# A change to a kernel

A Trainium2 kernel in raw Bass. Each change is traced through the code before it is run; then its result is given, and at the end why.

## The inputs

From the reference program:

~~~python
D_MODEL = 2048
BATCH = 1
SEQ = 512
DEPTH = 2
DEC_BATCH = 8
DEC_SEQ = 4
PAST_LEN = 2048
PAGE_SIZE = 128
WINDOW = 128
ATT_HEAD_DIM = 64
ATT_Q_HEADS = D_MODEL // ATT_HEAD_DIM
ATT_KV_HEADS = 8
ATT_GROUP = ATT_Q_HEADS // ATT_KV_HEADS
ATT_INNER = ATT_Q_HEADS * ATT_HEAD_DIM
ATT_KV_WIDTH = ATT_KV_HEADS * ATT_HEAD_DIM
ATT_BLOCK = WINDOW
ATT_IN_COLS = ATT_INNER + 2 * ATT_KV_WIDTH + ATT_INNER
M_HEADS = 8
M_DV = D_MODEL // M_HEADS
M_DK = M_DV // 2
M_QK_WIDTH = M_HEADS * M_DK
M_INNER = M_HEADS * M_DV
M_CHUNK = 64
M_IN_COLS = 2 * M_QK_WIDTH + 3 * M_INNER + 2 * M_HEADS
N_ATT_LAYERS = (DEPTH + 1) // 2
N_MLSTM_LAYERS = DEPTH // 2
NORM_EPS = 1e-6
kernel_name = "hybrid_swa_sink_mlstm_sandwich_adaln_step"
_drawn_inputs = setup_inputs
def setup_inputs(seed: int = 0) -> dict:
    key = jax.random.key(seed)
    ks = jax.random.split(key, 24)
    f32 = jnp.float32
    w_buf = min(WINDOW, PAST_LEN)
    nrm = lambda k, shape, s=1.0: (jax.random.normal(k, shape, f32) * s).astype(f32)
    b_if_i = nrm(ks[18], (N_MLSTM_LAYERS, M_HEADS), 0.1)
    b_if_f = jnp.broadcast_to(jnp.linspace(3.0, 6.0, M_HEADS, dtype=f32), (N_MLSTM_LAYERS, M_HEADS)) \
        + nrm(ks[19], (N_MLSTM_LAYERS, M_HEADS), 0.1)
    return {
        "x_prompt": nrm(ks[0], (BATCH, SEQ, D_MODEL)),
        "x_sample": nrm(ks[1], (DEC_BATCH, DEC_SEQ, D_MODEL)),
        "c_prompt": nrm(ks[2], (BATCH, D_MODEL)),
        "c_sample": nrm(ks[3], (DEC_BATCH, D_MODEL)),
        "cache_k": nrm(ks[4], (N_ATT_LAYERS, DEC_BATCH, w_buf, ATT_KV_HEADS, ATT_HEAD_DIM)),
        "cache_v": nrm(ks[5], (N_ATT_LAYERS, DEC_BATCH, w_buf, ATT_KV_HEADS, ATT_HEAD_DIM)),
        "state_C": nrm(ks[6], (N_MLSTM_LAYERS, DEC_BATCH, M_HEADS, M_DK, M_DV)),
        "state_n": nrm(ks[7], (N_MLSTM_LAYERS, DEC_BATCH, M_HEADS, M_DK)),
        "state_m": nrm(ks[8], (N_MLSTM_LAYERS, DEC_BATCH, M_HEADS)),
        "w_ada": nrm(ks[9], (DEPTH, D_MODEL, 3 * D_MODEL), 0.5 * D_MODEL ** -0.5),
        "b_ada": nrm(ks[10], (DEPTH, 3 * D_MODEL), 0.02),
        "g_pre": 1.0 + nrm(ks[11], (DEPTH, D_MODEL), 0.02),
        "g_post": 1.0 + nrm(ks[12], (DEPTH, D_MODEL), 0.02),
        "w_in_attn": nrm(ks[13], (N_ATT_LAYERS, D_MODEL, ATT_IN_COLS), D_MODEL ** -0.5),
        "sinks": nrm(ks[14], (N_ATT_LAYERS, ATT_Q_HEADS), 0.5),
        "w_out_attn": nrm(ks[15], (N_ATT_LAYERS, ATT_INNER, D_MODEL), ATT_INNER ** -0.5),
        "w_in_mlstm": nrm(ks[16], (N_MLSTM_LAYERS, D_MODEL, M_IN_COLS), D_MODEL ** -0.5),
        "b_if_mlstm": jnp.concatenate([b_if_i, b_if_f], axis=-1),
        "g_head_mlstm": 1.0 + nrm(ks[20], (N_MLSTM_LAYERS, M_HEADS, M_DV), 0.02),
        "w_out_mlstm": nrm(ks[17], (N_MLSTM_LAYERS, M_INNER, D_MODEL), M_INNER ** -0.5),
    }
def setup_inputs(seed=0):
    import zlib
    import numpy as np
    out = dict(_drawn_inputs(seed))
    spreads = {}
    factors = {'g_post': 5.008, 'g_head_mlstm': 8.0}
    for name, (base, spread) in spreads.items():
        noise = np.random.default_rng([zlib.crc32(name.encode()), seed]).standard_normal(out[name].shape)
        drawn = base * np.exp(spread * noise) if base else spread * noise
        out[name] = __import__('jax').numpy.asarray(drawn.astype(out[name].dtype))
    for name, factor in factors.items():
        out[name] = (out[name] * factor).astype(out[name].dtype)
    return out
~~~

## The kernel

This version passes the check below. Parts that the changes do not touch are left out, as marked.

~~~python
from contextlib import ExitStack
import numpy as np
import concourse.bass as bass
from concourse import mybir
F32 = mybir.dt.float32
F32R = mybir.dt.float32r
ALU = mybir.AluOpType
ACT = mybir.ActivationFunctionType
AX = mybir.AxisListType.X
ds = bass.ds
P = 128
D = 2048
KT = D // P
TP = 512
NB, ND = 8, 4
TS = NB * ND
T = TP + TS
HT = T // 2
NSEQ = 1 + NB
WIN = 128
QH, KVH, HD = 32, 8, 64
GR = 4
MH, DK, DV = 8, 128, 256
# ... lines 24 to 26 left out
OWNER = dict(A="d", Z="d", O="d", Q="a", K="a", V="a", Y="a", G="a")
L0P = "VQQQQK"
L0K = "ZZ" + L0P
L0Z = "Z" * 10
# ... lines 31 to 37 stand in the diff
    return {ph: sum(n * sum(size(k) for k in ks) for p, n, ks in PHASES[:i])
            for i, (ph, _, _) in enumerate(PHASES)}
UNITS = dict.fromkeys("ZOQKVYG", 1) | {"A": 0}
KINDS = {ph: ks for ph, _, ks in PHASES}
# ... lines 42 to 44 left out
FREED0 = {w: first_of(PHASES, lambda k, w=w: int(OWNER[k] == w)) for w in "ad"}
# ... lines 46 to 52 stand in the diff
SW = 4 * 512
MROWS = 105
C_ID, C_ONE, C_SLP, C_SLS, C_SEL = 0, 128, 256, 288, 296
C_OH, C_O3, C_SS = 305, 313, 337
C_FIX = C_SS + 2 * TS
# ... lines 58 to 69 left out
        for half in range(2):
# ... lines 71 to 105 left out
def offsets(sizes, at=0):
    out = {}
    for name, size in sizes:
        out[name] = (at, size)
        at += size
# ... lines 111 to 120 stand in the diff
              ("nsT", 64), ("nout", 72), ("cm", 128), ("sm", 32), ("bm", 10)])
SLOW = dict(allow_slow_non_contiguous=True)
def val(base, per, it, k=0):
    r, c = it
    n = base + c * per + k
    return n if r is None else r * per + n
# ... lines 127 to 130 left out
        self.eng, self.sem, self.base, self.k, self.it, self.per = eng, sem, 0, 0, (None, 0), 0
# ... lines 132 to 136 left out
        self.base, self.k, self.it, self.per = self.base + self.k, 0, (reg, 0), per
    def leave(self, iters):
        assert self.k == self.per, f"a loop body has {self.k} steps, not {self.per}"
        self.base, self.k, self.it, self.per = self.base + iters * self.per, 0, (None, 0), 0
def trunk(nc, x_prompt, x_sample, c_prompt, c_sample, cache_k, cache_v, state_C, state_n, state_m,
# ... lines 142 to 144 left out
    with ExitStack() as ctx:
        def sb(name, shape, dt=F32):
            return ctx.enter_context(nc.sbuf_tensor(name, shape, dt))
        def sem(name):
            return ctx.enter_context(nc.semaphore(name))
        h_hi = sb("h_hi", [P, KT, T], F32R)
        h_lo = sb("h_lo", [P, KT, T], F32R)
        obuf = sb("obuf", [P, KT, T])
        raw = [sb(f"raw{i}", [P, D]) for i in range(2)]
        w_hi = [sb(f"w_hi{i}", [P, D], F32R) for i in range(2)]
        w_lo = [sb(f"w_lo{i}", [P, D], F32R) for i in range(2)]
        cT = sb("cT", [P, KT * NSEQ + 32 - NSEQ])
        modT = sb("modT", [P, 96, NSEQ])
        misc = sb("misc", [P, T])
        gT = sb("gT", [P, 80])
        fix = sb("fix", [P, C_FIX])
        nsink = sb("nsink", [P, QH + 8])
        st = sb("st", [P, 40])
        warm = sb("warm", [P, 1])
        arena = sb("arena", [P, ARENA])
        PJ = ctx.enter_context(nc.psum_tensor("PJ", [P, 4, 512], F32))
        MX = ctx.enter_context(nc.psum_tensor("MX", [P, 4, 512], F32))
        def area(table, name):
            a, n = table[name]
            return arena[:, a:a + n]
        ident = fix[:, C_ID:C_ID + P]
        ones = fix[:, C_ONE:C_ONE + P]
        xw = area(XW, "x").rearrange("p (k t) -> p k t", k=KT)
# ... lines 173 to 178 stand in the diff
        u_raw = [area(UW, f"strip{i}") for i in range(RING)]
# ... lines 180 to 185 left out
        PTs, PTn = area(A0, "ckraw"), area(A0, "soft")[0:TS, 1056:1184]
        cv = area(A0, "cv").rearrange("p (b c) -> p b c", b=NB)
        ckT, ckS = area(A0, "ckT"), area(A0, "ckS")
# ... lines 189 to 197 stand in the diff
        vt1 = area(A1, "vtok").rearrange("p (c e) -> p c e", c=4)
# ... lines 199 to 201 left out
        ks, vs = ksv[:, 0:P], ksv[:, P:3 * P]
# ... lines 203 to 208 left out
        S = area(A1, "S").rearrange("p (c e) -> p c e", c=4)
# ... lines 210 to 238 left out
        a0_in = [sem(f"a0_in{i}") for i in range(4)]
        w_in = [sem("w_in0"), sem("w_in1")]
        hi_done = sem("hi_done")
        lo_done = sem("lo_done")
        w_used = sem("w_used")
        freed = {"a": sem("freed_a"), "d": sem("freed_d")}
# ... lines 245 to 248 left out
        mod_copied, mod_turned, bias_in = sem("mod_copied"), sem("mod_turned"), sem("bias_in")
        ct_rows, ct_ps, ct_ready = sem("ct_rows"), sem("ct_ps"), sem("ct_ready")
# ... lines 251 to 253 left out
        xt_done = sem("xt_done")
        xe_a, xe_d = sem("xe_a"), sem("xe_d")
        sq_made, sq_used = sem("sq_made"), sem("sq_used")
        ms_ready, rt_ready = sem("ms_ready"), sem("rt_ready")
# ... lines 258 to 262 left out
        xs_done = sem("xs_done")
        A_ready = sem("A_ready")
        hs_done, hs_hi, hs_ready = sem("hs_done"), sem("hs_hi"), sem("hs_ready")
        hh_hi = sem("hh_hi")
        h_ready = sem("h_ready")
# ... lines 268 to 275 left out
        ts_ready, pts_done, pvs_ready = sem("ts_ready"), sem("pts_done"), sem("pvs_ready")
        sc_ready, pmax_ready, pexp_ready, pn_ready = (sem("sc_ready"), sem("pmax_ready"),
# ... lines 278 to 284 stand in the diff
        tr1_ready, vt_done, wk_done, rb_done = sem("tr1_ready"), sem("vt_done"), sem("wk_done"), sem("rb_done")
# ... lines 286 to 316 left out
        def unit_no(ph, it, e, j=0):
            ks = KINDS[ph]
# ... lines 319 to 321 left out
        def slot_of(ph, e, j=0):
            return (UNIT0[ph] + sum(UNITS[k] for k in KINDS[ph][:e]) + j) % 2
        def pair_of(ph, e):
            return (ENTRY0[ph] + e) % 2
        def landed_at(ph, it, e, j=0):
            ks = KINDS[ph]
            per = sum(UNITS[k] for k in ks)
            at = UNIT0[ph] + sum(UNITS[k] for k in ks[:e]) + j - RAW0
            r, c = it
            n = 16 * ((at + c * per) // 2 + 1)
# ... lines 332 to 337 stand in the diff
            return ap.unsqueeze(3).broadcast_to([P, ap.shape[1], NB, ND])
# ... lines 339 to 343 left out
        def c_cols(k):
            return cT[:, NSEQ * k:NSEQ * k + 32]
# ... lines 346 to 352 left out
        def _(sp):
# ... lines 354 to 381 left out
            sp.wait_ge(c_in, 32)
# ... lines 383 to 395 stand in the diff
                for e in range(len(L0K)):
# ... lines 397 to 399 left out
            def out_units(ph, w, arena_free=()):
                load(ph, (None, 0), 0, 0, w[:, :, 0:P])
                def block(k, s, split):
                    before = fixed(sp, split)
                    sp.wait_ge(xt_done, 5)
# ... lines 405 to 451 left out
        def _(pool):
            bada = b_ada.rearrange("l n -> (l n)").unsqueeze(0)
            brow = misc[MROWS:MROWS + 1, 0:512]
# ... lines 455 to 461 stand in the diff
                if t < 4:
                    pool.dma_start(raw[t % 2][:, :], x_prompt[0, P * t:P * t + P, :]).then_inc(x_in[t % 2], 16)
# ... lines 464 to 472 stand in the diff
                            src = sinks.rearrange("o (m a l h) -> (o a l) m h", m=GR, a=2, l=2)[2 * a + bl]
                            p0 = 64 * a + 32 * bl
                            for h in range(2):
# ... lines 476 to 486 stand in the diff
            pool.dma_start(area(A0, "negs"), const[:, C_NEGS:C_NEGS + 1056]).then_inc(mask_in, 16)
# ... lines 488 to 574 left out
        @block.tensor
# ... lines 576 to 597 stand in the diff
                s, pair = slot_of(ph, e), pair_of(ph, e)
                se, v = freed_at(ph, it, e - 2)
                pe.wait_ge(se, v)
# ... lines 601 to 608 stand in the diff
                    hi = w_hi[s][:, P * k:P * k + P]
                    lo = w_lo[s][:, P * k:P * k + P]
                    for n, (w, h) in enumerate(((hi, h_hi), (hi, h_lo), (lo, h_hi))):
                        for f in range(2):
                            last = mm(PJ[:, 2 * pair + f, 0:HT], w, h[:, k, HT * f:HT * f + HT],
                                      start=(k == 0 and n == 0), stop=(k == KT - 1 and n == 2))
                    if k == KT - 1:
# ... lines 616 to 621 stand in the diff
            pe.wait_ge(ct_rows, 1)
            for k in range(KT):
                last = tr(MX[:, 3, NSEQ * k:NSEQ * k + NSEQ], c_rows[:, P * k:P * k + P], ident[0:NSEQ, 0:NSEQ])
            last.then_inc(ct_ps, 1)
            pe.wait_ge(ct_ready, 1)
            def turn_x(t):
                n = P if t < 4 else TS
                pe.wait_ge(x_in[t % 2], 16 * (t // 2 + 1))
                if t:
                    pe.wait_ge(xe_a, 2 * t)
                    pe.wait_ge(xe_d, 2 * t)
                else:
                    pe.wait_ge(g_ready, 1)
                for k in range(KT):
                    last = tr(MX[:, k // 4, n * (k % 4):n * (k % 4) + n], raw[t % 2][0:n, P * k:P * k + P],
                              ident[0:n, 0:n])
                last.then_inc(xt_done, 1)
# ... lines 639 to 645 left out
            it0 = (None, 0)
# ... lines 647 to 661 stand in the diff
                for c in range(4):
                    tr(MX[:, 0, P * c:P * c + P], vT[:, P * c:P * c + P], ident)
                tr(MX[:, 1, 0:P], kT[:, P + 384:P + 512], ident)
                tr(MX[0:TS, 1, P:2 * P], vT[:, TP:T], ident)
                tr(MX[0:TS, 1, 2 * P:3 * P], kT[:, P + TP:P + T], ident).then_inc(tv_ready, 1)
# ... lines 667 to 704 left out
            def scores(m, y):
                j, bp, _ = step(2 * y)
                if y:
                    pe.wait_ge(pmax_ready, val(0, 16, m, 2 * y))
                for bl in range(2):
                    b = 2 * bp + bl
                    for half in range(2):
                        hs = slice(64 * half, 64 * half + 64)
# ... lines 713 to 716 left out
            def p_turn(m, x):
                pe.wait_ge(pn_ready, val(0, 32, m, 2 * x + 2))
# ... lines 719 to 725 stand in the diff
                a = j // 2
                pe.wait_ge(pt_done, val(0, 16, m, 2 * y + 2))
                pe.wait_ge(om_done, val(1, OM, m, 2 * y + 4))
                for bl in range(2):
                    b = 2 * bp + bl
                    for kb in range(2):
                        if b == 0 and kb == 0:
                            continue
                        for half in range(2):
                            last = mm(MX[64 * half:64 * half + 64, 3, P * bl:P * bl + P],
                                      vtok[:, P * (b - 1 + kb) + 64 * a:P * (b - 1 + kb) + 64 * a + 64],
                                      PT[half][:, 256 * bl + P * kb:256 * bl + P * kb + P],
                                      start=(kb == 0 or b == 0), stop=(kb == 1))
                last.then_inc(pv_ready, 1)
            def attend(m, p):
# ... lines 741 to 746 left out
                if p in (4, 8):
# ... lines 748 to 771 stand in the diff
            def strip(landed, j):
                at = fixed(pe, landed)
                pe.wait_ge(ct_ready, 1)
# ... lines 775 to 937 left out
        def _(act):
# ... lines 939 to 953 left out
            def round_hi(ph, it, e, j=0):
                s = slot_of(ph, e, j)
                act.wait_ge(w_in[s], landed_at(ph, it, e, j))
                if not (ph == "l0p" and e < 2):
                    act.wait_ge(w_used, unit_no(ph, it, e, j - 1))
                if ph == "gate":
                    fn(w_hi[s][:, :].rearrange("p (k a n) -> p k a n", k=KT, n=32)[:, :, 0:2, 0:8],
                       raw[s][:, 0:KT * 16].rearrange("p (k a n) -> p k a n", k=KT, n=8),
                       ACT.Copy).then_inc(hi_done, 1)
                    return
                fn(w_hi[s][:, :], raw[s][:, :], ACT.Copy).then_inc(hi_done, 1)
            def mod_copy(n):
# ... lines 966 to 972 stand in the diff
                        act.wait_ge(x_ready, x_from + k + 1)
                    if base + k >= 2:
                        act.wait_ge(sq_used, base + k - 1)
                    fn(sqb[:, k % 2, :], xw[:, k, :], ACT.Square).then_inc(sq_made, 1)
            def root(n):
                fn(warm[:, 0:1], warm[:, 0:1], ACT.Sqrt)
# ... lines 979 to 987 stand in the diff
                        fn(h_hi[:, ds(r * 2 + i, 1), 0:TP].rearrange("p o t -> p (o t)"),
                           obuf[:, ds(r * 2 + i, 1), 0:TP].rearrange("p o t -> p (o t)"), ACT.Identity,
                           bias=modT[:, ds(r * 2 + (48 * l + i), 1), 0:1].rearrange("p a b -> p (a b)"))\
                            .then_inc(hh_hi, 1)
# ... lines 992 to 1018 stand in the diff
                    act.wait_ge(tv_ready, val(0, 1, m, 1))
                    act.wait_ge(kv_stored, val(32, 64, m))
                    fn(vtok, MX[:, 0, :], ACT.Copy).then_inc(tv_done, 1)
                    fn(kout, MX[:, 1, 0:P], ACT.Copy).then_inc(tv_done, 1)
                    fn(vks[0:TS, 0:P], MX[0:TS, 1, P:2 * P], ACT.Copy).then_inc(tv_done, 1)
                    fn(vks[0:TS, P:2 * P], MX[0:TS, 1, 2 * P:3 * P], ACT.Copy).then_inc(tv_done, 1)
                if p in (2, 5):
                    half = p // 3
                    act.wait_ge(smax_ready, val(0, 2, m, half + 1))
                    fn(SPs, SPs, ACT.Exp, bias=st[:, 1:2], accum_out=st[:, 2:3]).then_inc(sexp_ready, 1)
                    fn(st[:, 4:5], st[:, 3:4], ACT.Exp).then_inc(sexp_ready, 1)
                if p in (4, 8):
                    half = p // 8
# ... lines 1032 to 1058 stand in the diff
                act.wait_ge(w_used, ended(ph, it, e))
                r, c = it
                if kind == "Z" and (ph == "l0" or e < 2):
                    block = L0Z_BLOCKS[e] if ph == "l0z" else r * 4 + (4 * c + n)
                    fn(obuf[:, ds(block, 1), :].rearrange("p o (a t) -> p (o a) t", a=2), pj(pair),
                       ACT.Tanh, scale=0.5).then_inc(th_done, 1)
# ... lines 1065 to 1079 left out
                if kind == "K":
# ... lines 1081 to 1084 left out
                    fn(two(kS[64:128, P:]), pj(pair, slice(0, 64)), ACT.Copy).then_inc(freed["a"], 1)
                if kind == "V":
                    fn(two(vT), pj(pair), ACT.Copy).then_inc(freed["a"], 1)
            def layer0(ph, it, m):
                size = len(KINDS[ph])
                for e in range(size + 1):
                    if e:
                        empty0(ph, it, m, e - 1)
# ... lines 1093 to 1099 stand in the diff
            layer0("l0p", it0, None)
# ... lines 1101 to 1256 left out
        def _(dve):
# ... lines 1258 to 1272 left out
            def split_lo(ph, it, e, j=0):
                s = slot_of(ph, e, j)
                dve.wait_ge(hi_done, unit_no(ph, it, e, j) + 1)
                if ph == "gate":
                    view = "p (k a n) -> p k a n"
                    tt(w_lo[s][:, :].rearrange(view, k=KT, n=32)[:, :, 0:2, 0:8],
                       raw[s][:, 0:KT * 16].rearrange(view, k=KT, n=8),
                       w_hi[s][:, :].bitcast(F32).rearrange(view, k=KT, n=32)[:, :, 0:2, 0:8],
                       ALU.subtract).then_inc(lo_done, 1)
                else:
                    tt(w_lo[s][:, :], raw[s][:, :], w_hi[s][:, :].bitcast(F32), ALU.subtract)\
# ... lines 1284 to 1290 stand in the diff
                    dve.wait_ge(sq_used, KT * n)
                else:
                    dve.wait_ge(sums_ready, n // 2)
                ts(two(rB), MX[:, 0:2, 0:HT], 1.0 / D, EPS, ALU.mult, ALU.add).then_inc(ms_ready, 1)
            def inverse(n):
                dve.wait_ge(rt_ready, n)
                chain(dve.reciprocal(rB, rB))
            def gain(l):
# ... lines 1299 to 1305 stand in the diff
                chain(tt(G, G, gp, ALU.mult))
            def norm_split(l, n):
                A = modT[:, 48 * l + 16:48 * l + 32, :]
                xs = obuf[:, :, TP:T]
                x4 = xs.rearrange("p k (b t) -> p k b t", t=ND)
# ... lines 1311 to 1318 left out
                def scale(k):
                    stt(obuf[:, ds(k, 1), 0:TP].rearrange(row), xw[:, ds(k, 1), 0:TP].rearrange(row),
                        A[:, ds(k, 1), 0:1].rearrange("p a b -> p (a b)"), rB[:, 0:TP], ALU.mult, ALU.mult)\
                        .then_inc(xs_done, 1)
                def low(k):
                    dve.wait_ge(hh_hi, k + (2 * KT * l + 1))
                    stt(h_lo[:, ds(k, 1), 0:TP].rearrange(row), obuf[:, ds(k, 1), 0:TP].rearrange(row),
                        modT[:, ds(k + 48 * l, 1), 0:1].rearrange("p a b -> p (a b)"),
                        h_hi[:, ds(k, 1), 0:TP].rearrange(row).bitcast(F32), ALU.add, ALU.subtract)\
# ... lines 1328 to 1334 stand in the diff
                        scale(r * 2 + (2 + i))
                        low(r * 2 + i)
                low(KT - 2)
                low(KT - 1)
            def split_out(n, blocks):
# ... lines 1340 to 1363 stand in the diff
            dve.memset(kS[:, 0:P], 0.0).then_inc(pads, 1)
            def soft_sample(m, half):
# ... lines 1366 to 1368 left out
                dve.wait_ge(ss_ready, val(0, 2, m, half + 1))
                slope = fix[:, ds(g * 2 + (C_SLS + half), 1)]
                nsk = nsink[:, ds(g + (QH + 4 * half), 1)]
# ... lines 1372 to 1382 left out
            def gate_sample(m, half):
# ... lines 1384 to 1386 left out
                hs = slice(64 * half, 64 * half + 64)
# ... lines 1388 to 1391 left out
            def soft(m, x):
                r, c = m
                g = c if r is None else r + c
                j, bp, half = x // 4, x // 2 % 2, x % 2
                pb, o = PP[x % 2], 8 + 16 * (x % 2)
                dve.wait_ge(sc_ready, val(0, 8, m, x // 2 + 1))
# ... lines 1398 to 1414 stand in the diff
                g = c if r is None else r + c
                j, bp, half = x // 4, x // 2 % 2, x % 2
                dve.wait_ge(pv_ready, val(0, 8, m, x // 2 + 1))
                hs = slice(64 * half, 64 * half + 64)
                ob = obuf[hs, ds(g * 4 + j, 1), 256 * bp:256 * bp + 256].rearrange("p o t -> p (o t)")
                if j < 2:
                    tt(ob, ob, MX[hs, 3, 0:256], ALU.mult).then_inc(om_done, 1)
                else:
                    cp(ob, MX[hs, 3, 0:256]).then_inc(om_done, 1)
            def attend(m, p):
                if p == 0:
                    dve.wait_ge(ck_ready, val(0, 1, m, 1))
                    for j in range(2):
                        cols = slice(512 * j, 512 * j + 512)
                        cp(ckT[:, cols], MX[:, 2 + j, :]).then_inc(ck_done, 1)
                        cp(ckS[0:64, cols], MX[64:128, 2 + j, :]).then_inc(ck_done, 1)
                        cp(ckS[64:128, cols], MX[0:64, 2 + j, :]).then_inc(ck_done, 1)
# ... lines 1432 to 1448 stand in the diff
                stt(ob, ob, 1.0, pj(pair_of(ph, e)), ALU.add, ALU.mult).then_inc(freed["d"], 1)
            def gated_z(e):
                dve.wait_ge(th_done, 2 * (GR - 1) + e + 1)
                t = tz[e % 2]
                stt(two(t), two(t), 1.0, pj(pair_of("l0z", e)), ALU.add, ALU.mult).then_inc(freed["d"], 1)
                dve.wait_ge(freed["d"], FREED0["d"]["l0z"] + e + 1)
# ... lines 1455 to 1457 left out
            def layer0(ph, it, m):
                r, c = it
                size, nz = len(KINDS[ph]), 0
                for e in range(size + 1):
                    if e:
# ... lines 1463 to 1468 left out
                            nz += 1
# ... lines 1470 to 1480 stand in the diff
                layer0("l0", (r, 0), (r, 0))
            chain.leave(GR - 1)
            layer0("l0z", it0, (None, GR - 1))
            dve.wait_ge(zg_done, 8)
            dve.wait_ge(om_done, 1 + OM * GR)
            dve.memset(st[:, 0:1], 0.0).then_inc(u_used, RING)
# ... lines 1487 to 1756 left out
~~~

## The check

Each version is built for the chip and then run in the instruction-level simulator with its race detector on. The run must end, and the outputs must be finite and agree with the reference within bounds. A version can fail by a data race, a semaphore race, a deadlock, NaN or inf, wrong values, a read of memory that it has not written, or a refusal by the build. The simulator fills memory that was never written with NaN and refuses most reads of bytes that still belong to an earlier tile. The race detector takes semaphore waits and drains, with what follows from them, as order. Queue order serves between TensorE's matmuls and transposes, except in the row-tile case below; on another engine it does not order a compute instruction's write after an earlier compute instruction's read, whatever the distance. It also counts as data races, when nothing orders them, two engines on one PSUM bank and 32-partition quadrant, reads included; two matmuls from different row tiles of one tiling mode into one bank and quadrant; and two Pool instructions in which different Q7 cores both read or both write the same 16 partitions, the cores being counted from each operand's start partition. A wait on an engine's compute instruction covers its earlier compute instructions. Most reads of SBUF or PSUM bytes last written under another tensor's name are refused, padding included.

## Change 1, to the kernel above

~~~diff
--- before.py
+++ after.py
@@ -31,7 +31,7 @@
 L0Z_BLOCKS = [12, 13, 2, 3, 6, 7, 10, 11, 14, 15]
 OM = 20
 L1K = "QKVVZOZO"
-ATT_POINTS = 28
+ATT_POINTS = 29
 PHASES = [("ada0", 1, "A" * 8), ("l0p", 1, L0P), ("l0", GR - 1, L0K), ("l0z", 1, L0Z), ("out0", 1, "Y" * KT), ("gate", 1, "G"),
           ("l1", MH, L1K), ("out1", 1, "Y" * KT)]
 def first_of(kinds, size):
@@ -46,7 +46,10 @@
 RAW0 = UNIT0["l0p"]
 SEGS = dict(out0=[(0, 2, None), (2, 4, (0, 2 * D, 8)), (6, 8, (1, 0, 12))],
             out1=[(0, 2, None), (2, 4, (1, 2 * D, 20)), (6, 8, None)])
-SQ_PARTS = {(5, 1): range(0, 4), (5, 3): range(4, 8), (6, 1): range(8, 12), (6, 3): range(12, KT)}
+SQ_PARTS = {(2, 2): range(0, 4), (2, 3): range(4, 8), (3, 0): range(8, 12), (3, 1): range(12, KT)}
+ADA0_COLS = [4, 0, 5, 1, 6, 2, 7, 3]
+X_AT = {(0, 1): 0, (0, 3): 1, (1, 1): 2, (1, 3): 3, (2, 1): 4}
+EARLY_AT = {(4, 2): (0, 0), (4, 3): (1, 0), (5, 2): (0, 1), (5, 3): (1, 1), (7, 2): (0, 2), (7, 3): (1, 2)}
 STRIPS = 4
 RING = 4
 PIECES = [(kg, t) for kg in range(4) for t in range(5)]
@@ -111,10 +114,10 @@
     assert at <= ARENA, at
     return out
 UW = offsets([(f"strip{i}", SW) for i in range(RING)])
-XW = offsets([("x", KT * T), ("sq", 2 * T), ("r", T), ("vec", P)])
+XW = offsets([("x", KT * T), ("sq", 2 * T), ("r", T), ("vec", P), ("hs", 4 * TP)])
 A0 = offsets([("q", 4 * TP), ("qs", P), ("kT", P + T), ("kS", P + T), ("vT", T), ("vtok", TP),
               ("vks", 256), ("kout", P), ("ckraw", 1024), ("cv", 1024), ("ckT", 1024), ("ckS", 1024),
-              ("soft", 1540), ("negd", 768), ("negs", 1056)])
+              ("soft", 1536), ("negd", 768), ("negs", 1056)])
 A1 = offsets([("q", T), ("k", T), ("v", 2 * T), ("vtok", 4 * DV), ("wk", 4 * P), ("R", T), ("RB", TP), ("RS", 3 * TS), ("ksv", 3 * P), ("wks", 2 * P), ("wbh", 8), ("wbq", 16),
               ("S", 4 * DV), ("n", 8), ("D", TP), ("qa", T), ("qn", T), ("emt", T), ("h", 2 * T),
               ("cs", NB * DV), ("sb", 3 * TS), ("Ds", TS), ("Uc", 40), ("wc", 40), ("wb", 64),
@@ -173,6 +176,7 @@
         xflat = area(XW, "x")
         sqb = area(XW, "sq").rearrange("p (a t) -> p a t", a=2)
         rB = area(XW, "r")
+        hsc = area(XW, "hs").rearrange("p (k t) -> p k t", k=4)
         gvec = area(XW, "vec")[0:80, :]
         c_rows = area(XW, "x")[0:NSEQ, 0:D]
         c_tanh = area(XW, "x")[0:NSEQ, D:2 * D]
@@ -189,9 +193,8 @@
         tz = [ckT[:, 0:T], ckS[:, 0:T]]
         soft = area(A0, "soft")
         SPs = soft[:, 0:1056]
-        PB = 2 * P + 1
-        PP = [soft[:, 2 * PB * i:2 * PB * i + 2 * PB].rearrange("p (b k) -> p b k", b=2) for i in range(2)]
-        PT = [soft[:, 1028:1540], misc[:, 0:TP]]
+        PP = [soft[:, 0:512], soft[:, 512:1024]]
+        PT = [soft[:, 1024:1536], misc[:, 0:TP]]
         negd, negs = area(A0, "negd"), area(A0, "negs")
         q1, k1, v1 = area(A1, "q"), area(A1, "k"), area(A1, "v").rearrange("p (a t) -> p a t", a=2)
         hsq = v1
@@ -278,7 +281,6 @@
                                                       sem("pexp_ready"), sem("pn_ready"))
         tr_ready, pt_done, pv_ready = sem("tr_ready"), sem("pt_done"), sem("pv_ready")
         om_done, zg_done = sem("om_done"), sem("zg_done")
-        sink_set = sem("sink_set")
         gl_in, gate_done = sem("gl_in"), sem("gate_done")
         gate_d, gate_a = sem("gate_d"), sem("gate_a")
         gate_ps, gate_v, gate_cols = sem("gate_ps"), sem("gate_v"), sem("gate_cols")
@@ -332,6 +334,8 @@
             return n if r is None else r * (8 * per) + n
         def pj(pair, parts=slice(0, P)):
             return PJ[parts, 2 * pair:2 * pair + 2, 0:HT]
+        def ada_ps(e):
+            return (PJ if e < 4 else MX)[:, 2 * (e % 2):2 * (e % 2) + 2, :]
         def two(ap):
             return ap.rearrange("p (a t) -> p a t", a=2)
         def per_seq(ap):
@@ -383,13 +387,13 @@
             for u in range(32):
                 if u >= 4:
                     sp.wait_ge(a0_used, u - 3)
-                if u == 28:
+                if u == 12:
                     sp.wait_ge(xt_done, 5)
                     for e in range(2):
                         load_entry("l0p", (None, 0), e)
                 slot = obuf[:, 4 * (u % 4):4 * (u % 4) + 4, 0:512]
                 sp.dma_start(slot, ada[:, 0, 4 * (u % 4):4 * (u % 4) + 4,
-                                       512 * (u // 4):512 * (u // 4) + 512]).then_inc(a0_in[u % 4], 16)
+                                       512 * ADA0_COLS[u // 4]:512 * ADA0_COLS[u // 4] + 512]).then_inc(a0_in[u % 4], 16)
             for e in range(2, len(L0P)):
                 load_entry("l0p", (None, 0), e)
             with sp.Fori(0, GR - 1) as r:
@@ -455,7 +459,8 @@
             def bias(a, first=False):
                 if not first:
                     pool.wait_ge(mod_turned, a)
-                pool.dma_start(brow, bada[:, ds(a * 512, 512)]).then_inc(bias_in, 16)
+                col = ADA0_COLS[a] if a < 8 else a
+                pool.dma_start(brow, bada[:, ds(col * 512, 512)]).then_inc(bias_in, 16)
             for t in range(5):
                 if t >= 2:
                     pool.wait_ge(xt_done, t - 1)
@@ -464,9 +469,11 @@
                 else:
                     pool.dma_start(raw[0][0:TS, :], x_sample.rearrange("b t d -> (b t) d"))\
                         .then_inc(x_in[0], 16)
-                if t:
-                    bias(t - 1, t == 1)
                 if t == 1:
+                    bias(0, True)
+                if t == 3:
+                    bias(1)
+                if t == 4:
                     pool.dma_start(nsink[:, 0:QH], sinks.broadcast_to([P, QH])).then_inc(sink_in, 16)
                     for a in range(2):
                         for bl in range(2):
@@ -476,11 +483,12 @@
                                 dst = nsink[p0:p0 + 32, QH + 4 * h:QH + 4 * h + 4]
                                 pool.dma_start(dst, src[:, h:h + 1].rearrange("m h -> h m").broadcast_to([32, GR]), **SLOW)\
                                     .then_inc(sink_in, 16)
-            for a in range(4, 8):
-                bias(a)
+            bias(2)
             pool.wait_ge(xe_a, 10)
             pool.wait_ge(xe_d, 10)
             pool.dma_start(x_spill, xflat).then_inc(spilled, 16)
+            for a in range(3, 8):
+                bias(a)
             pool.wait_ge(spilled, 16)
             pool.wait_ge(h_ready, KT)
             pool.dma_start(area(A0, "negd"), const[:, C_NEGD:C_NEGD + 768]).then_inc(mask_in, 16)
@@ -576,22 +584,21 @@
         def _(pe):
             mm, tr = pe.matmul, pe.transpose
             def ada_products(ph, it, e, mid=None):
-                pair = pair_of(ph, e)
+                acc = ada_ps(e)[:, 0, :]
                 for q in range(4):
                     u = 4 * e + q
                     pe.wait_ge(a0_in[u % 4], 16 * (u // 4 + 1))
                     for j in range(4):
-                        last = mm(PJ[32 * j:32 * j + 32, 2 * pair, :], c_cols(4 * q + j),
+                        last = mm(acc[32 * j:32 * j + 32, :], c_cols(4 * q + j),
                                   obuf[:, 4 * (u % 4) + j, 0:512], start=(q == 0), stop=(q == 3))
                     last.then_inc(a0_used, 1)
                     if mid:
                         mid(q)
             def ada_turn(ph, it, e, n):
-                pair = pair_of(ph, e)
                 pe.wait_ge(mod_copied, n + 1)
                 pe.wait_ge(bias_in, n * 16 + 16)
                 for j in range(4):
-                    last = mm(PJ[:, 2 * pair + 1, 9 * j:9 * j + 9], misc[0:MROWS + 1, P * j:P * j + P],
+                    last = mm(ada_ps(e)[:, 1, 9 * j:9 * j + 9], misc[0:MROWS + 1, P * j:P * j + P],
                               fix[0:MROWS + 1, C_SEL:C_SEL + NSEQ], start=True, stop=True)
                 last.then_inc(mod_turned, 1)
             def entry(ph, it, e, points={}, h_base=None):
@@ -601,8 +608,8 @@
                 pe.wait_ge(lo_done, unit_no(ph, it, e) + 1)
                 block(s, pair, points, h_base)
             def block(s, pair, points, h_base):
-                if h_base in (0, 2 * KT):
-                    pe.wait_ge(hs_ready, h_base // (2 * KT) + 1)
+                if h_base == 2 * KT:
+                    pe.wait_ge(hs_ready, 5)
                 for k in range(KT):
                     if h_base is not None:
                         pe.wait_ge(h_ready, h_base + k + 1)
@@ -616,6 +623,22 @@
                         last.then_inc(w_used, 1)
                     if k in points:
                         points[k]()
+            def early(e, g):
+                s, pair = slot_of("l0p", e), pair_of("l0p", e)
+                if g == 0:
+                    pe.wait_ge(freed["d"], 3 + e)
+                    pe.wait_ge(lo_done, e + 1)
+                pe.wait_ge(hs_ready, g + 1)
+                for k in range(4 * g, 4 * g + 4):
+                    pe.wait_ge(h_ready, k + 1)
+                    hi = w_hi[s][:, P * k:P * k + P]
+                    lo = w_lo[s][:, P * k:P * k + P]
+                    for n, (w, h) in enumerate(((hi, h_hi), (hi, h_lo), (lo, h_hi))):
+                        for f in range(2):
+                            last = mm(PJ[:, 2 * pair + f, 0:HT], w, h[:, k, HT * f:HT * f + HT],
+                                      start=(k == 0 and n == 0), stop=(k == KT - 1 and n == 2))
+                    if k == KT - 1:
+                        last.then_inc(w_used, 1)
             pe.wait_ge(const_in, 16)
             pe.wait_ge(vec_in, 48)
             tr(MX[:, 2, 0:80], gvec, ident[0:80, 0:80]).then_inc(vec_ps, 1)
@@ -647,15 +670,21 @@
             for e in range(8):
                 if e >= 2:
                     pe.wait_ge(*freed_at("ada0", it0, e - 2))
+                if e == 4:
+                    pe.wait_ge(ms_ready, 1)
                 def between(j, e=e):
                     if j == 1 and e:
                         ada_turn("ada0", it0, e - 1, e - 1)
-                    if j == 2 and e < 5:
-                        turn_x(e)
+                    if (e, j) in X_AT:
+                        turn_x(X_AT[e, j])
                     if (e, j) in SQ_PARTS:
                         sums(0, SQ_PARTS[e, j])
+                    if (e, j) in EARLY_AT:
+                        early(*EARLY_AT[e, j])
                 ada_products("ada0", it0, e, between)
             ada_turn("ada0", it0, 7, 7)
+            early(0, 3)
+            early(1, 3)
             def kv_turn(m):
                 pe.wait_ge(freed["a"], val(FREED0["a"]["l0p"], 6, m, 6))
                 pe.wait_ge(om_done, val(1, OM, m))
@@ -719,7 +748,7 @@
                 if x % 2:
                     pe.wait_ge(pt_done, val(0, 16, m, x))
                 for c in range(4):
-                    last = tr(MX[:, 2, P * c:P * c + P], PP[x % 2][:, c // 2, P * (c % 2):P * (c % 2) + P], ident)
+                    last = tr(MX[:, 2, P * c:P * c + P], PP[x % 2][:, P * c:P * c + P], ident)
                 last.then_inc(tr_ready, 1)
             def pv(m, y):
                 j, bp, _ = step(2 * y)
@@ -748,24 +777,22 @@
                     sample_turn(m, p // 8)
                 if p == 9:
                     sample_pv(m, 1)
-                if p >= 12 and p % 2 == 0:
-                    p_turn(m, p - 12)
+                if 14 <= p < ATT_POINTS and p % 2 == 0:
+                    pv(m, (p - 14) // 2)
                 if 10 <= p < 26 and p % 2 == 0:
                     scores(m, (p - 10) // 2)
-                if p >= 12 and p % 2 == 0:
-                    p_turn(m, p - 11)
-                if p >= 13 and p % 2:
-                    pv(m, (p - 13) // 2)
+                if 0 <= p - 12 < 16:
+                    p_turn(m, p - 12)
             POINTS = (4, 8, 11, KT - 1)
-            def layer0(ph, it, m, h_base=None):
-                for e in range(len(KINDS[ph])):
+            def layer0(ph, it, m):
+                for e in range(2 if ph == "l0p" else 0, len(KINDS[ph])):
                     points = {}
                     for i, k in enumerate(POINTS):
                         p = attend_points(e, i)
                         if m is not None and p < ATT_POINTS:
                             points[k] = lambda p=p: attend(m, p)
-                    entry(ph, it, e, points, h_base if e == 0 else None)
-            layer0("l0p", it0, None, 0)
+                    entry(ph, it, e, points)
+            layer0("l0p", it0, None)
             with pe.Fori(0, GR - 1) as r:
                 layer0("l0", (r, 0), (r, 0))
             layer0("l0z", it0, (None, GR - 1))
@@ -966,7 +993,7 @@
                 act.wait_ge(a0_used, 4 * n + 4)
                 if n:
                     act.wait_ge(mod_turned, n)
-                fn(misc[0:MROWS, 0:512], PJ[0:MROWS, 2 * pair_of("ada0", n), :], ACT.Copy).then_inc(mod_copied, 1)
+                fn(misc[0:MROWS, 0:512], ada_ps(n)[0:MROWS, 0, :], ACT.Copy).then_inc(mod_copied, 1)
             def squares(base, blocks=range(KT), x_from=None):
                 for k in blocks:
                     if x_from is not None:
@@ -979,9 +1006,9 @@
                 act.wait_ge(ms_ready, n)
                 fn(rB, rB, ACT.Sqrt).then_inc(rt_ready, 1)
             def modulate(l, n):
-                act.wait_ge(hs_done, l + 1)
+                act.wait_ge(hs_done, 4 + l)
                 fn(h_hi[:, :, TP:T], obuf[:, :, TP:T], ACT.Copy).then_inc(hs_hi, 1)
-                act.wait_ge(A_ready, l + 1)
+                act.wait_ge(A_ready, 4 + l)
                 with act.Fori(0, KT // 2) as r:
                     for i in range(2):
                         act.wait_ge(xs_done, r * 2 + (KT * l + i + 1))
@@ -992,27 +1019,46 @@
             def split_out(blocks):
                 for k in blocks:
                     fn(h_hi[:, k, :], obuf[:, k, :], ACT.Copy).then_inc(hh_hi, 1)
-            for e in range(8):
-                if e:
-                    mod_copy(e - 1)
-                if e == 5:
-                    act.wait_ge(xe_a, 10)
-                    act.wait_ge(xe_d, 10)
-                for q in range(4):
-                    if (e, q) in SQ_PARTS:
-                        squares(0, SQ_PARTS[e, q])
-                if e == 7:
-                    root(1)
-                if e < 5:
-                    n = P if e < 4 else TS
-                    act.wait_ge(xt_done, e + 1)
-                    act.wait_ge(ct_ready, 1)
-                    for b in range(2):
-                        fn(xw[:, 4 * b:4 * b + 4, P * e:P * e + n],
-                           MX[:, b, 0:4 * n].rearrange("p (k t) -> p k t", k=4), ACT.Copy).then_inc(xe_a, 1)
+            def x_out(t):
+                n = P if t < 4 else TS
+                act.wait_ge(xt_done, t + 1)
+                act.wait_ge(ct_ready, 1)
+                for b in range(2):
+                    fn(xw[:, 4 * b:4 * b + 4, P * t:P * t + n],
+                       MX[:, b, 0:4 * n].rearrange("p (k t) -> p k t", k=4), ACT.Copy).then_inc(xe_a, 1)
+            def modulate_group(g):
+                act.wait_ge(hs_done, g + 1)
+                fn(h_hi[:, 4 * g:4 * g + 4, TP:T], obuf[:, 4 * g:4 * g + 4, TP:T], ACT.Copy)\
+                    .then_inc(hs_hi, 1)
+                act.wait_ge(A_ready, g + 1)
+                for k in range(4 * g, 4 * g + 4):
+                    act.wait_ge(xs_done, k + 1)
+                    fn(h_hi[:, k, 0:TP], hsc[:, k % 4, :], ACT.Identity, bias=modT[:, k, 0:1])\
+                        .then_inc(hh_hi, 1)
+            x_out(0)
+            x_out(1)
+            mod_copy(0)
+            x_out(2)
+            x_out(3)
+            mod_copy(1)
+            x_out(4)
+            act.wait_ge(xe_a, 10)
+            act.wait_ge(xe_d, 10)
+            squares(0, range(8))
+            mod_copy(2)
+            squares(0, range(8, KT))
+            root(1)
+            mod_copy(3)
+            modulate_group(0)
+            round_hi("l0p", it0, 0)
+            round_hi("l0p", it0, 1)
+            modulate_group(1)
+            mod_copy(4)
+            mod_copy(5)
+            modulate_group(2)
+            mod_copy(6)
             mod_copy(7)
-            round_hi("l0p", it0, 0)
-            modulate(0, 0)
+            modulate_group(3)
             act.wait_ge(spilled, 16)
             def attend(m, p):
                 if p == 0:
@@ -1032,27 +1078,19 @@
                     act.wait_ge(ts_ready, val(0, 2, m, half + 1))
                     fn(PTs, MX[:, 0:2, :].rearrange("p a t -> p (a t)"), ACT.Copy).then_inc(pts_done, 1)
                     fn(PTn, MX[0:TS, 2, 0:P], ACT.Copy).then_inc(pts_done, 1)
-                if p == 10:
-                    act.wait_ge(ts_ready, val(0, 2, m, 2))
-                if 10 <= p < ATT_POINTS and p % 2 == 0:
-                    r, c = m
-                    g = c if r is None else r + c
-                    for x in (p - 12, p - 11):
-                        if x >= 0:
-                            act.wait_ge(tr_ready, val(0, 16, m, x + 1))
-                            fn(PT[x % 2], MX[:, 2, :], ACT.Copy).then_inc(pt_done, 1)
-                        if x + 2 < 16:
-                            head = g * 8 + (2 * ((x + 2) // 4) + x % 2)
-                            fn(PP[x % 2][:, :, 2 * P:PB], nsink[:, ds(head, 1)].unsqueeze(1).broadcast_to([P, 2, 1]),
-                               ACT.Copy, scale=-1.0).then_inc(sink_set, 1)
-                    for x in (p - 10, p - 9):
-                        if x < 16:
-                            o = 8 + 16 * (x % 2)
-                            act.wait_ge(pmax_ready, val(0, 16, m, x + 1))
-                            for bl in range(2):
-                                pb = PP[x % 2][:, bl, :]
-                                fn(pb, pb, ACT.Exp, bias=st[:, o + bl:o + 1 + bl],
-                                   accum_out=st[:, o + 6 + bl:o + 7 + bl]).then_inc(pexp_ready, 1)
+                if 0 <= p - 12 < 16:
+                    x = p - 12
+                    act.wait_ge(tr_ready, val(0, 16, m, x + 1))
+                    fn(PT[x % 2], MX[:, 2, :], ACT.Copy).then_inc(pt_done, 1)
+                if 0 <= p - 10 < 16:
+                    x = p - 10
+                    o = 8 + 16 * (x % 2)
+                    act.wait_ge(pmax_ready, val(0, 16, m, x + 1))
+                    for bl in range(2):
+                        pb = PP[x % 2][:, 256 * bl:256 * bl + 256]
+                        fn(pb, pb, ACT.Exp, bias=st[:, o + 2 + bl:o + 3 + bl],
+                           accum_out=st[:, o + 6 + bl:o + 7 + bl]).then_inc(pexp_ready, 1)
+                    fn(st[:, o + 8:o + 10], st[:, o + 4:o + 6], ACT.Exp).then_inc(pexp_ready, 1)
             def empty0(ph, it, m, e):
                 kinds = KINDS[ph]
                 kind, pair, n = kinds[e], pair_of(ph, e), kinds[:e].count(kinds[e])
@@ -1093,7 +1131,8 @@
                         if m is not None:
                             attend(m, attend_points(e - 1, 3))
                     if e < size:
-                        round_hi(ph, it, e + 1)
+                        if ph != "l0p" or e:
+                            round_hi(ph, it, e + 1)
                         if m is not None:
                             for i in range(3):
                                 attend(m, attend_points(e, i))
@@ -1284,7 +1323,7 @@
                         .then_inc(lo_done, 1)
             def mod_empty(ph, e, n):
                 dve.wait_ge(mod_turned, n + 1)
-                cp(modT[:, ds(n * 4, 4), :], PJ[:, 2 * pair_of(ph, e) + 1, 0:36].rearrange("p (k s) -> p k s", k=4))\
+                cp(modT[:, ds(ADA0_COLS[n] * 4, 4), :], ada_ps(e)[:, 1, 0:36].rearrange("p (k s) -> p k s", k=4))\
                     .then_inc(freed["d"], 1)
             def mean_square(n):
                 if n % 2:
@@ -1299,7 +1338,7 @@
                 A = modT[:, 48 * l + 16:48 * l + 32, :]
                 gp = gT[:, KT * l:KT * l + KT].unsqueeze(2).broadcast_to([P, KT, NSEQ])
                 stt(A, A, 1.0, gp, ALU.add, ALU.mult).then_inc(A_ready, 1)
-                dve.wait_ge(A_ready, l + 1)
+                dve.wait_ge(A_ready, 4 + l)
             def gate_gain(l):
                 G = modT[:, 48 * l + 32:48 * l + 48, :]
                 gp = gT[:, 32 + KT * l:32 + KT * l + KT].unsqueeze(2).broadcast_to([P, KT, NSEQ])
@@ -1328,7 +1367,7 @@
                         .then_inc(h_ready, 1)
                 scale(0)
                 scale(1)
-                dve.wait_ge(hs_hi, l + 1)
+                dve.wait_ge(hs_hi, 4 + l)
                 tt(h_lo[:, :, TP:T], xs, h_hi[:, :, TP:T].bitcast(F32), ALU.subtract).then_inc(hs_ready, 1)
                 with dve.Fori(0, KT // 2 - 1) as r:
                     for i in range(2):
@@ -1340,24 +1379,59 @@
                 for k in blocks:
                     dve.wait_ge(hh_hi, k + (n * KT + 1))
                     tt(h_lo[:, k, :], obuf[:, k, :], h_hi[:, k, :].bitcast(F32), ALU.subtract).then_inc(h_ready, 1)
-            for e in range(8):
-                if e:
-                    mod_empty("ada0", e - 1, e - 1)
-                if e == 7:
-                    mean_square(1)
-                    inverse(1)
-                if e < 5:
-                    n = P if e < 4 else TS
-                    dve.wait_ge(xt_done, e + 1)
-                    for b in range(2, 4):
-                        cp(xw[:, 4 * b:4 * b + 4, P * e:P * e + n],
-                           MX[:, b, 0:4 * n].rearrange("p (k t) -> p k t", k=4)).then_inc(xe_d, 1)
-            mod_empty("ada0", 7, 7)
-            split_lo("l0p", it0, 0)
+            def x_out(t):
+                n = P if t < 4 else TS
+                dve.wait_ge(xt_done, t + 1)
+                for b in range(2, 4):
+                    cp(xw[:, 4 * b:4 * b + 4, P * t:P * t + n],
+                       MX[:, b, 0:4 * n].rearrange("p (k t) -> p k t", k=4)).then_inc(xe_d, 1)
+            def norm_group(g):
+                ks = slice(4 * g, 4 * g + 4)
+                A = modT[:, 16 + 4 * g:20 + 4 * g, :]
+                gp = gT[:, ks].unsqueeze(2).broadcast_to([P, 4, NSEQ])
+                stt(A, A, 1.0, gp, ALU.add, ALU.mult).then_inc(A_ready, 1)
+                dve.wait_ge(A_ready, g + 1)
+                xs = obuf[:, ks, TP:T]
+                x4 = xs.rearrange("p k (b t) -> p k b t", t=ND)
+                chain(tt(x4, xw[:, ks, TP:T].rearrange("p k (b t) -> p k b t", t=ND), per_seq(A[:, :, 1:NSEQ]), ALU.mult))
+                chain(tt(xs, xs, rB[:, TP:T].unsqueeze(1).broadcast_to([P, 4, TS]), ALU.mult))
+                tt(x4, x4, per_seq(modT[:, ks, 1:NSEQ]), ALU.add).then_inc(hs_done, 1)
+                def low(k):
+                    dve.wait_ge(hh_hi, k + 1)
+                    stt(h_lo[:, k, 0:TP], hsc[:, k % 4, :], modT[:, k, 0:1],
+                        h_hi[:, k, 0:TP].bitcast(F32), ALU.add, ALU.subtract).then_inc(h_ready, 1)
+                for k in range(4 * g, 4 * g + 4):
+                    stt(hsc[:, k % 4, :], xw[:, k, 0:TP], A[:, k - 4 * g, 0:1], rB[:, 0:TP],
+                        ALU.mult, ALU.mult).then_inc(xs_done, 1)
+                    if k == 4 * g + 1:
+                        dve.wait_ge(hs_hi, g + 1)
+                        tt(h_lo[:, ks, TP:T], xs, h_hi[:, ks, TP:T].bitcast(F32), ALU.subtract).then_inc(hs_ready, 1)
+                    if k > 4 * g:
+                        low(k - 1)
+                low(4 * g + 3)
+            x_out(0)
+            x_out(1)
+            mod_empty("ada0", 0, 0)
+            x_out(2)
+            x_out(3)
+            mod_empty("ada0", 1, 1)
+            x_out(4)
+            mod_empty("ada0", 2, 2)
+            mean_square(1)
+            inverse(1)
             dve.wait_ge(sink_in, 16 * 9)
             chain(ts(nsink[:, :], nsink[:, :], -1.0, None, ALU.mult))
-            gain(0)
-            norm_split(0, 1)
+            norm_group(0)
+            split_lo("l0p", it0, 0)
+            split_lo("l0p", it0, 1)
+            mod_empty("ada0", 3, 3)
+            norm_group(1)
+            mod_empty("ada0", 4, 4)
+            mod_empty("ada0", 5, 5)
+            norm_group(2)
+            mod_empty("ada0", 6, 6)
+            mod_empty("ada0", 7, 7)
+            norm_group(3)
             dve.wait_ge(spilled, 16)
             dve.wait_ge(h_ready, KT)
             dve.memset(kT[:, 0:P], 0.0).then_inc(pads, 1)
@@ -1398,17 +1472,20 @@
                 if x >= 2:
                     dve.wait_ge(tr_ready, val(0, 16, m, x - 1))
                 head = g * 8 + (2 * j + half)
-                chain(stt(pb[:, :, 0:2 * P], negd[:, 256 * bp:256 * bp + 512].rearrange("p (b k) -> p b k", b=2),
-                          fix[:, ds(head + C_SLP, 1)], MX[:, half, :].rearrange("p (b k) -> p b k", b=2),
+                nsk = nsink[:, ds(head, 1)].broadcast_to([P, 2])
+                chain(stt(pb, negd[:, 256 * bp:256 * bp + 512], fix[:, ds(head + C_SLP, 1)], MX[:, half, :],
                           ALU.mult, ALU.add))
-                dve.wait_ge(sink_set, val(0, 16, m, x + 1))
-                dve.tensor_reduce(st[:, o:o + 2], pb, AX, ALU.max, negate=True).then_inc(pmax_ready, 1)
+                chain(dve.tensor_reduce(st[:, o:o + 2], pb.rearrange("p (b k) -> p b k", b=2), AX, ALU.max,
+                                        negate=True))
+                chain(tt(st[:, o + 2:o + 4], st[:, o:o + 2], nsk, ALU.min))
+                tt(st[:, o + 4:o + 6], st[:, o + 2:o + 4], nsk, ALU.subtract).then_inc(pmax_ready, 1)
             def norm(m, x):
                 pb, o = PP[x % 2], 8 + 16 * (x % 2)
-                dve.wait_ge(pexp_ready, val(0, 32, m, 2 * x + 2))
-                chain(dve.reciprocal(st[:, o + 12:o + 14], st[:, o + 6:o + 8]))
+                dve.wait_ge(pexp_ready, val(0, 48, m, 3 * x + 3))
+                chain(tt(st[:, o + 10:o + 12], st[:, o + 6:o + 8], st[:, o + 8:o + 10], ALU.add))
+                chain(dve.reciprocal(st[:, o + 12:o + 14], st[:, o + 10:o + 12]))
                 for bl in range(2):
-                    q = pb[:, bl, 0:2 * P]
+                    q = pb[:, 256 * bl:256 * bl + 256]
                     ts(q, q, st[:, o + 12 + bl:o + 13 + bl], 0.5, ALU.mult, ALU.mult).then_inc(pn_ready, 1)
             def gate_prompt(m, x):
                 r, c = m
@@ -1432,17 +1509,16 @@
                 if p in (2, 5):
                     soft_sample(m, p // 3)
                     norm_sample(m, p // 3)
-                if p == 11:
+                if p == 12:
                     gate_sample(m, 0)
                     gate_sample(m, 1)
-                if 10 <= p < 26 and p % 2 == 0:
+                if 10 <= p < 26:
                     soft(m, p - 10)
-                    soft(m, p - 9)
-                    norm(m, p - 10)
-                    norm(m, p - 9)
-                if 13 <= p < ATT_POINTS and p % 2:
+                if 11 <= p < 27:
+                    norm(m, p - 11)
+                if 14 <= p < ATT_POINTS and p % 2 == 0:
+                    gate_prompt(m, p - 14)
                     gate_prompt(m, p - 13)
-                    gate_prompt(m, p - 12)
             def empty_z(ph, it, e, blk, nth):
                 dve.wait_ge(th_done, nth)
                 ob = obuf[:, ds(blk, 1), :].rearrange("p o (a t) -> p (o a) t", a=2)
@@ -1470,11 +1546,12 @@
                         if m is not None:
                             attend(m, attend_points(e - 1, 3))
                     if e < size:
-                        split_lo(ph, it, e + 1)
+                        if ph != "l0p" or e:
+                            split_lo(ph, it, e + 1)
                         if m is not None:
                             for i in range(3):
                                 attend(m, attend_points(e, i))
-            LOOP_D = 2 * (4 + 2) + 16 * (1 + 1)
+            LOOP_D = 2 * (4 + 2) + 16 * (3 + 2)
             layer0("l0p", it0, None)
             with dve.Fori(0, GR - 1) as r:
                 chain.enter(r, LOOP_D)
~~~

### Trace

1. Hunks in order.
 - Constants: ATT_POINTS becomes 29; SQ_PARTS, ADA0_COLS, X_AT and EARLY_AT are set.
 - Tables: XW gains `hs` (2048 words); `soft` shrinks to 1536; PP and PT are re-cut; `sink_set` goes.
 - `ada_ps`: steps 0-3 in PJ, 4-7 in MX.
 - SP: l0p loads move to u==12, and the column order is permuted. Pool: biases and sinks are re-timed.
 - PE: `early`, `hs_ready` value 5, re-timed `turn_x`, sums, `p_turn` and `pv`.
 - ACT and DVE: prologue by groups, exps per x with a sink exp, LOOP_D 16*(3+2).

2. Space. XW = 8704+1088+544+128+2048 = 12512 words. A0 = 12416 and A1 = 12418. Does 12512 pass `assert at <= ARENA`? The ARENA line is left out. The printed SBUF tensors besides the arena make about 40537 words, so 12512 more gives 53049 words = 212196 bytes, below about 208 KiB. An ARENA that holds it can exist; the bound itself stays unseen.

3. Prologue start-up: can it hang?
 - PE does `turn_x` 0 and 1 in e=0. At (1,1) it does `ada_turn(0)`, needing mod_copied 1 and bias_in 16. ACT gives the copy after x_out(1); Pool gives bias(0) at t==1.
 - Pool's t=3 load precedes `bias(1)`, which waits mod_turned 1. Its t=4 load waits xt_done 3, reached at (1,1).
 - At (2,1) `turn_x(4)` needs xe 8, which both engines give before mod 1.
 - SP at u=12 waits a0_used 9 and xt_done 5. PE at (2,1) needs only u=8 and 9, so this ends.
 - Sums at (2,2) and (2,3) use squares 0-7. ACT then does mod_copy(2) on a0_used 12, and squares 8-15 serve (3,0) and (3,1).
 No cycle here.

4. PSUM. e=4 uses MX 0-1, where sums lay: `pe.wait_ge(ms_ready, 1)` follows the DVE read. e=5 uses MX 2-3, read by x_out before xe_d 10. Squares wait for xe_d 10, and ms_ready follows from them. e=6 and e=7 wait freed d 5 and 6. `early(0,0)` takes PJ 0-1 after freed d 3 (mod_empty 2); `early(1,0)` takes PJ 2-3 after freed d 4. The banks are clear.

5. `early` progress. At (4,3) freed d 4 needs mod_empty(3), that is mod_turned 4 from (4,1), and norm_group(0) with both split_lo before it. ACT rounds both entries after modulate_group(0), and loads were issued at u=12. mod_copy(4) at ACT comes after modulate_group(1), which needs DVE's mod_empty(3) only. Group 2 needs mod_turned 6 at (6,1); group 3 needs the turn after the loop. Nothing loops back.

6. Values of modulation. ADA0_COLS puts n=0 in modT[16:20], n=1 in modT[0:4], and so on: group g uses n=2g for A and n=2g+1 for the shift. Groups 2 and 3 come after mod_empty 4,5 and 6,7. Program order suits the values; completion order is a separate question.

7. Question: is each DVE write of modT complete before `stt(A, A, 1.0, gp, ...)` reads it on the same engine? The Trainium skill's VectorE page says the DRAIN between DVE instructions does not make a read after a write safe, and the detector counts waits and drains.
 - Group 0: modT[16:20] from mod_empty(0). `mean_square`, `inverse` and the nsink `chain` wait between. Ordered.
 - Group 1: modT[20:24] from mod_empty(2), before those chains. Ordered. The shift modT[4:8] from mod_empty(3) is read after two chains in norm_group. Ordered.
 - Group 2: modT[24:28] from mod_empty(4), freed d value 5. Then mod_empty(5) waits mod_turned 6. That turn is at e=6, j=1, after PE's wait for freed d 5. So the wait carries mod_empty(4) back to DVE. Ordered.
 - Group 3: modT[28:32] from mod_empty(6), freed d value 7. Then mod_empty(7) waits mod_turned 8, and `norm_group(3)` issues its stt at once.

8. Does mod_turned 8 imply freed d 7? PE's ada_turn(7) waits mod_copied 8 and bias_in 128. The last freed wait of PE before it is at e=7, for e-2=5: value 6. mod_copy(7) waits a0_used 32 and mod_turned 7. Pool's bias(7) waits mod_turned 7. `early` at (7,2) and (7,3) waits hs_ready 3 and h_ready up to 12, which DVE raises in norm_group(2), before mod_empty(6). None covers mod_empty(6).

9. Does something on DVE itself cover it? Between that cp and the stt stand only the wait on mod_turned 8 and mod_empty(7)'s cp. The cp carries `.then_inc(freed["d"], 1)`, and DVE does not wait on it there. The wait inside norm_group, `dve.wait_ge(A_ready, g + 1)`, comes after the reading stt. In the older code the nsink `chain` stood between mod_empty(7) and `gain(0)`; it now stands before group 0. So the write of modT[28:32] and the stt that reads and rewrites it are unordered on every schedule. The bodies of `cp` and `stt` are left out; printed calls put explicit `chain` or waits around dependent uses.

10. Other prologue accesses. hsc in group g+1 overwrites columns read in group g: ACT reads are covered by hh_hi, DVE reads by the two chains. h_lo tails go by hs_hi and hs_ready; PE waits hs_ready g+1. Negd's DMA waits h_ready 16, past the hsc reads.

11. Attention. soft has three chains and norm two, matching LOOP_D. pexp_ready gives 3 per x, with 48 per m matching. soft(x+2) waits tr_ready x+1. p_turn on even x follows pv(y), which waits pt_done 2y+2. The last pv(7) is at p=28, inside 29. soft(0) overwrites SPs after sc_ready, which follows PE's sample work. st columns reach 39 of 40. The sink algebra, exp(min(-max,-sink)+sink), agrees.

12. Forecast: the weightiest finding is the DVE read after write on modT[28:32], met on every schedule in the prologue and reported by the detector. A build refusal over the unseen ARENA is possible but unsupported. Deadlock and wrong values found no footing. A data race is expected.

Verdict before the run: it fails with a data race (chance of passing: 10 in 100).

### Result

The version failed with a data race.

~~~text
RaceCondition: Single-core race (core 0)
READ(modT) without proper synchronization with prior op WRITE(modT) which is DVE instruction #68, but this READ is only synchronized with DVE instructions through #67.
Prior Instruction I-10287 : DVE TensorCopy wait:S[mod_turned]>=7 out=[dt.float32@modT_set+252:[[864, 128], [1, 36]]] in=[dt.float32@MX_set+512:[[2048, 128], [1, 36]]]  update:S[freed_d]++1
Current Instruction I-10290 : DVE TensorScalarPtr out=[dt.float32@modT_set+252:[[864, 128], [1, 36]]] in=[dt.float32@modT_set+252:[[864, 128], [1, 36]], 1, dt.float32@gT_set+12:[[80, 128], [1, 4], [0, 9]]] op0=AluOpType.add reverse0=False op1=AluOpType.mult reverse1=False apply_transpose=False is_tensor_scalar_addr=False is_scalar_tensor_tensor=True is_tensor_tensor_scan=False negate_second_output=False  update:S[A_ready]++1
~~~

## Trying a fix

Steps 7 to 9 found it. The prior write, waiting `mod_turned` 7, is mod_empty(6) into modT[28:32], offset 28*9=252. The current read is the `stt` opening `norm_group(3)`. A DVE wait on freed d can supply completion before that call; the other groups are covered.

~~~diff
--- before.py
+++ after.py
@@ -1432,4 +1432,5 @@
             mod_empty("ada0", 6, 6)
             mod_empty("ada0", 7, 7)
+            dve.wait_ge(freed["d"], 8)
             norm_group(3)
             dve.wait_ge(spilled, 16)
~~~

The eight `mod_empty` calls raise `freed["d"]` once each, so value 8 covers both mod_empty(6) and mod_empty(7) before the reading `stt`. All eight are issued earlier on DVE, so the wait cannot hang, and no chain count or space changes. Later increments follow the wait. The remaining risk is a fault in the re-timed attention that this race hid; the recount of its semaphores found none. Chance of passing: 77 in 100.

The patched version passed the check.

The pass confirms the cause: a DVE wait on `freed["d"]` before `norm_group(3)` removes the race, and no second fault showed in the simulator; the patched version was not run on a chip. Value 7 would cover the copy that the `stt` needs. Value 8 also waits for mod_empty(7), whose output modT[12:16] that `stt` does not touch. The change stays whole. The wait could equally stand inside `norm_group`, before its first `stt`, with value `2 * g + 1`.

## Why change 1 failed

The deciding rule, from the check's statement, is that the race detector takes waits and drains, with what follows from them, as order, and so not DVE's queue order. Before the change, the nsink `chain` stood between `mod_empty("ada0", 7, 7)` and `gain(0)`.

Harm on a chip is unclear: the Trainium skill's VectorE page calls same-engine read-after-write unsafe, but in its measurements one intervening DVE op removed the stale read, and here the `mod_empty("ada0", 7, 7)` copy intervenes.

The trace in hindsight. Steps 7 to 9 decided it, and the message confirms them. Step 7 leaves out the page's remark on one intervening op, which bears on the chip and not on the check.

Step 11 is false in "st columns reach 39 of 40": with o = 24 the last printed slice, `st[:, o + 12:o + 14]`, ends at column 37.

Step 2 rested on the left-out ARENA value; the build produced a program, so that doubt is settled. Step 9 rested on the left-out bodies of `cp` and `stt`; the message shows no wait on the reader. The patched version's pass supports the attention recount in the simulator.

To carry over. When a chained instruction or a wait moves, check for each DVE read which wait covers the latest DVE write of those bytes, following semaphores through the other engines by value.
